# A change to a kernel

A Trainium2 kernel in raw Bass. Each change is traced through the code before it is run; then its result is given, and at the end why.

## The inputs

From the reference program:

~~~python
D_MODEL = 1024
BATCH = 1
SEQ = 1024
DEPTH = 1
CTX_LEN = 256
GRID_W = 64
MIX_WIDTH = D_MODEL
HY_WIDTH = MIX_WIDTH // 2
HG_WIDTH = MIX_WIDTH - HY_WIDTH
HG_HEADS = 4
HG_HEAD_DIM = HG_WIDTH // HG_HEADS
HY_ORDER = 2
HY_SHORT = 3
HY_BANDS = 16
HY_POS_DIM = 2 * HY_BANDS + 1
HY_FILTER_HIDDEN = 64
HY_DECAY_TARGET = 1e-2
HY_FAST_DECAY = 0.3
HY_SLOW_DECAY = 1.5
HY_WINDOW_SHIFT = 0.05
CHUNK = 64
N_EXPERTS = 16
CAPACITY_FACTOR = 2
EXPERT_FF = 2 * D_MODEL
IN_COLS = 3 * HY_WIDTH + 5 * HG_WIDTH
EPS = 1e-6
DEPTH_2 = 2
MIX_W = D_MODEL
FOURIER_W = MIX_W // 4
FOURIER_GROUPS = 4
FOURIER_GD = FOURIER_W // FOURIER_GROUPS
POOL_W = MIX_W // 4
POOL_WINDOWS = (2, 4, 8, 16)
POOL_GD = POOL_W // len(POOL_WINDOWS)
ATTN_W = MIX_W - FOURIER_W - POOL_W
QK_DIM = 64
V_DIM = 2 * QK_DIM
N_HEADS = ATTN_W // V_DIM
QK_W = N_HEADS * 2 * QK_DIM
Q_BLOCK = 128
ROPE_THETA = 10000.0
A_OFF = 0
B_OFF = A_OFF + FOURIER_W
Q_OFF = B_OFF + POOL_W
K_OFF = Q_OFF + QK_W
def setup_inputs(seed=0):
    out = dict(first_inputs(seed))
    for name, value in second_inputs(seed + 1).items():
        if name != "x":
            out[name + "_2"] = value
    return out
def setup_inputs(seed=0):
    import zlib
    import numpy as np
    out = dict(_drawn_inputs(seed))
    spreads = {}
    factors = {'ctx': 8.0,
     'c_ctx': 8.0,
     'hy_conv_b': 5.138,
     'hy_pos_b1': 3.801,
     'hy_freq1': 8.0,
     'hy_pos_b2': 3.218,
     'hy_freq2': 8.0,
     'hy_norm_g': 5.101,
     'hg_lb': 5.534,
     'hg_norm_g': 7.145,
     'norm2_g': 4.88,
     'ctx_2': 2.706,
     'norm_g_2': 4.217,
     'qk_norm_g_2': 8.0,
     'lam_vecs_2': 8.0,
     'subln_g_2': 7.177}
    for name, (base, spread) in spreads.items():
        noise = np.random.default_rng([zlib.crc32(name.encode()), seed]).standard_normal(out[name].shape)
        drawn = base * np.exp(spread * noise) if base else spread * noise
        out[name] = jnp.asarray(drawn.astype(out[name].dtype))
    for name, factor in factors.items():
        out[name] = (out[name] * factor).astype(out[name].dtype)
    return out
~~~

## The kernel

This version passes the check below. Parts that the changes do not touch are left out, as marked.

~~~python
import math
from contextlib import ExitStack, contextmanager
import concourse.bass as bass
import numpy as np
from concourse import mybir
F32 = mybir.dt.float32
F32R = mybir.dt.float32r
BF16 = mybir.dt.bfloat16
U32 = mybir.dt.uint32
ALU = mybir.AluOpType
ACT = mybir.ActivationFunctionType
AX = mybir.AxisListType.X
P = 128
D = 1024
KD = D // P
# ... lines 16 to 20 left out
BANK = 512
GRID = 64
# ... lines 23 to 25 left out
LEVELS = 7
HFF = 64
# ... lines 28 to 44 left out
        self.sem, self.n = sem, 0
# ... lines 46 to 51 left out
        self.sem, self.base = sem, 0
    def at(self, k):
        return self.base + 16 * k
    def close(self, k):
        self.base += 16 * k
class Core:
    def __init__(self, nc, io, tap):
        self.nc, self.io, self.tap = nc, io, tap
# ... lines 60 to 64 left out
        self.load = [Lane(self.sem(f"load_done_{i}")) for i in range(12)]
        self.store = [Lane(self.sem(f"store_done_{i}")) for i in range(8)]
        self.hstore = [Lane(self.sem(f"store_done_hw_{i}")) for i in range(8)]
    def sem(self, name):
        return self.stack.enter_context(self.nc.semaphore(name))
    def stored(self, eng, lanes):
        for lane in lanes:
            eng.wait_ge(lane.sem, lane.at(0))
    def dram(self, name, shape, dt=F32):
        kind = "ExternalOutput" if self.tap and name in self.tap else "Internal"
        return self.nc.dram_tensor(name, shape, dt, kind=kind).ap()
    def keep(self, name, shape, dt=F32):
        return self.stack.enter_context(self.nc.sbuf_tensor(name, shape, dt))
class Stage:
    def __init__(self, core, name):
        self.core, self.nc, self.name = core, core.nc, name
# ... lines 81 to 85 left out
    def sb(self, name, shape, dt=F32):
        return self.stack.enter_context(self.nc.sbuf_tensor(f"{self.name}_{name}", shape, dt))
# ... lines 88 to 90 left out
    def sem(self, name):
        core = self.core
        s = core.zeroed_sems.pop() if core.zeroed_sems else core.sem(f"stage_{core.n_stage_sems}_{self.name}_{name}")
        core.n_stage_sems += 1
        core.used_sems.append(s)
        return s
# ... lines 97 to 100 left out
        core = self.core
        mine, core.used_sems = core.used_sems, []
# ... lines 103 to 111 left out
VEC_A = [("c", 8), ("c_ctx", 8), ("c_2", 8), ("c_ctx_2", 8), ("norm1_g", 8), ("norm2_g", 8),
         ("norm_g_2", 16), ("hy_norm_g", 4), ("hg_norm_g", 1), ("hy_conv_w", 36), ("hy_conv_b", 12)]
VEC_B = [("hg_lb", 16), ("pool_scale_2", 4), ("subln_g_2", 2), ("ada_b", 48)]
VEC_C = [("hy_pos_b1", 1), ("hy_freq1", 1), ("hy_pos_b2", 1), ("hy_freq2", 1)]
class Parts:
    def __init__(self, st, name, shape):
        self.high, self.low = st.sb(name + "_high", shape, F32R), st.sb(name + "_low", shape, F32R)
# ... lines 119 to 121 left out
    nc.tensor.matmul(out, lhs[0], rhs[0], start=start, stop=False)
    nc.tensor.matmul(out, lhs[0], rhs[1], start=False, stop=False)
    return nc.tensor.matmul(out, lhs[1], rhs[0], start=False, stop=stop)
def offsets(vec):
    at, n = {}, 0
    for name, k in vec:
# ... lines 128 to 139 stand in the diff
        self.ss, self.rms = core.hy_rms[:, 0:2], core.hy_rms[:, 2:4]
        self.rooted = st.sem("first_rooted")
    def root_of(self, act, t):
        lane, count = self.lanes[t]
        act.wait_ge(lane.sem, lane.at(count))
        self.core.act(act, self.nc.scalar.activation(self.junk, self.x[t], ACT.Square, accum_out=self.ss[:, t:t + 1]))
        self.nc.scalar.activation(self.rms[:, t:t + 1], self.ss[:, t:t + 1], ACT.Sqrt, bias=self.core.eps[:, 0:1],
                                  scale=1.0 / D).then_inc(self.rooted, 1)
    def scale_by_root(self, dve, t):
        dve.wait_ge(self.rooted, t + 1)
        self.core.dve(dve, self.nc.vector.reciprocal(self.rms[:, t:t + 1], self.rms[:, t:t + 1]))
        self.core.dve(dve, self.nc.vector.tensor_scalar(self.x[t], self.x[t], self.rms[:, t:t + 1], None, ALU.mult))
def stage_mods(core, ahead_w, ahead_x, x):
    nc, io = core.nc, core.io
    groups = [("ada_w", 0, g) for g in range(4)]
# ... lines 155 to 162 stand in the diff
        w = [Parts(st, f"w{i}", [P, KD, BANK]) for i in range(RP)]
        lbmax, lbd = st.sb("lbmax", [P, 8]), st.sb("lbd", [P, 2, 8])
        lbe, lbs = st.sb("lbe", [P, 2, 8]), st.sb("lbs", [P, 8])
# ... lines 166 to 210 stand in the diff
                        last = nc.tensor.transpose(bank[1][:, o:o + 2], rows[i][:, s * P:(s + 1) * P],
                                                   core.ident[0:2, 0:2])
                    last.then_inc(turned, 1)
                for i in range(len(groups)):
                    for k in range(KD):
                        if k % (KD // 2) == 0:
                            pe.wait_ge(low, 1 + 2 * i + k // (KD // 2) + 1)
                        last = product(nc, bank[2 + i][0:2, :], silu[:, k:k + 9:8],
                                       w[i % RP][:, k, :], k == 0, k == KD - 1)
                    last.then_inc(w_used, 1)
                    if i:
                        to_columns(i - 1)
# ... lines 223 to 238 stand in the diff
                for t in range(2):
                    front.root_of(act, t)
# ... lines 241 to 254 stand in the diff
                core.dve(dve, nc.vector.tensor_tensor(core.lb[:, 0, :], lbe[:, 0, :], lbs[:, :], ALU.mult))
                core.dve(dve, nc.vector.tensor_tensor(core.lb[:, 1, :], lbe[:, 1, :], lbs[:, :], ALU.mult))
                dve.wait_ge(silu_done, 1)
                nc.vector.tensor_tensor(silu.low[:, :], silu_all[:, :], silu.high[:, :].bitcast(F32),
                                        ALU.subtract).then_inc(low, 1)
                def add_bias(i):
                    c = slice(i * BANK, (i + 1) * BANK)
                    dve.wait_ge(w_used, i + 1)
                    nc.vector.tensor_tensor(rows[i][:, :], bank[2 + i][0:2, :], bias[:, c], ALU.add
                                            ).then_inc(bias_added, 1)
                dve.wait_ge(biases, 16)
                for i in range(len(groups)):
                    for s, c in enumerate(halves):
# ... lines 268 to 274 left out
                add_bias(len(groups) - 1)
                dve.wait_ge(turned, len(groups))
                step(nc.vector.tensor_copy(core.mod1[:, 0:16, :], bank[1][:, 0:32].rearrange("p (c v) -> p c v", v=2)))
                for out, m, c0, v, g in (
                        (core.sc[0], core.mod1, 8, 0, AT_A["norm1_g"]), (core.sc[1], core.mod1, 8, 1, AT_A["norm1_g"])):
# ... lines 280 to 285 stand in the diff
def late_weights(core, i, k0, k1):
    l, g = LATE[i]
    return core.io["w_mod_2"][l, k0 * P:k1 * P, g * BANK:(g + 1) * BANK].rearrange("(k p) n -> p k n", p=P)
def late_rows(core, i):
    l, g = LATE[i]
    return core.mod_rows[1 + l][:, g * BANK:(g + 1) * BANK]
def late_product(core, out, raw, k):
    return core.nc.tensor.matmul(out, core.silu[:, 16 + k:16 + k + 9:8], raw, start=(k == 0), stop=(k == KD - 1))
class Vectors:
    FIRST, STEPS, SLOTS, DONE = 10, 4, 4, 6
    COLS, ROWS = (6, 7, 8, 9), (4, 5, 10, 11)
    def __init__(self, core, st, whole, x, junk):
        self.core, self.nc = core, core.nc
        self.jobs = [("col", g) for g in self.COLS] + [("row", g) for g in self.ROWS] + [("late", i) for i in range(LATE_EARLY)]
        self.N, self.NC, self.NR = len(self.jobs), len(self.COLS), len(self.ROWS)
        self.raw = [st.sb(f"vec{i}", [P, KD // 2, BANK]) for i in range(self.SLOTS)]
# ... lines 302 to 304 left out
        self.bias = [x[1 + r // 2][0:2, r % 2 * BANK:(r % 2 + 1) * BANK] for r in range(4)]
        self.bias_of = [(x[1 + i][0:2, 0:D], self.ROWS[2 * i]) for i in range(2)]
        self.loaded = [st.dma_sem(f"vec_loaded{i}") for i in range(self.SLOTS)]
        (self.half_used, self.summed, self.finished, self.biased, self.copied, self.picks, self.biases) = (
            st.sem(k) for k in ("vec_half_used", "vec_summed", "vec_finished", "vec_biased", "vec_copied", "vec_picks", "vec_biases"))
# ... lines 310 to 316 left out
        j, half = divmod(h, 2)
# ... lines 318 to 322 left out
        src = (late_weights(self.core, g, k, k + KD // 2) if kind == "late" else
               self.core.io["ada_w"][0, k * P:(k + KD // 2) * P, g * BANK:(g + 1) * BANK].rearrange("(k p) n -> p k n", p=P))
        pool.dma_start(self.raw[h % self.SLOTS][:, :, :], src).then_inc(self.loaded[h % self.SLOTS], 16)
    def load_biases(self, sp):
        for to, g in self.bias_of:
            sp.dma_start(to, self.core.io["ada_b"][0][g * BANK:(g + 2) * BANK].partition_broadcast(2)).then_inc(self.biases, 16)
    def add(self, dve, q):
        j, c = divmod(q, self.STEPS)
        kind, _ = self.jobs[j]
# ... lines 332 to 353 left out
        kind, _ = self.jobs[j]
# ... lines 355 to 374 left out
    def columns(self, dve):
        core, c0 = self.core, 4 * self.COLS[0]
# ... lines 377 to 386 left out
    def add_bias(self, dve, j):
        r = j - self.NC
        dve.wait_ge(self.finished, j + 1)
        if r == 0:
            dve.wait_ge(self.biases, 32)
        self.reuse_row(dve, r)
        self.nc.vector.tensor_tensor(self.rows[r % 2], self.row_bank[r % 2][0:2, :], self.bias[r], ALU.add).then_inc(self.biased, 1)
# ... lines 394 to 411 left out
    def close(self):
        for r in range(2):
            self.kept[r].close((self.N - self.NC) // 2)
# ... lines 415 to 417 left out
        self.core, self.nc = core, core.nc
        self.N = len(LATE) - LATE_MID
        self.raw = [t.rearrange("p (k n) -> p k n", n=BANK) for t in x]
        self.acc = [[t[:, v * BANK:(v + 1) * BANK] for v in range(2)] for t in whole]
        self.rows = [t[0:2, 0:BANK] for t in spent]
        self.bank = banks
        self.high, self.low = ([t[:, 4 * v:4 * v + 4, :].rearrange("p h t -> p (h t)") for v in range(2)] for t in staged)
# ... lines 425 to 476 left out
        to = self.bank[j % 2][0:2, :]
# ... lines 478 to 496 left out
class Waves:
    LOAD, LAYER, BEND, WRAP, SINE, KEEP = 10, (12, 17), (13, 18), (14, 19), (15, 20), 22
    def __init__(self, core, st, x):
        self.core, self.nc = core, core.nc
# ... lines 501 to 505 left out
        io = self.core.io
# ... lines 507 to 535 left out
    def keep(self, sp):
        sp.wait_ge(self.sines, 2)
        sp.dma_start(self.core.hy_wave, self.wave).then_inc(self.kept, 16)
class LateMods:
    RING, ROWS, N = 2, 2, LATE_MID
    def __init__(self, core, st, rows):
        self.core, self.nc = core, core.nc
        self.raw = [st.sb(f"raw{i}", [P, KD, BANK]) for i in range(self.RING)]
        self.rows = rows
        self.bank = st.banks(2)
        self.done, self.copied = (core.sem(f"late_{k}") for k in ("product", "rows_copied"))
        self.lane, self.kept = core.load[9:9 + self.RING], core.hstore[0:self.ROWS]
    def load(self, sp, j):
        if j >= self.RING:
            sp.wait_ge(self.done, j - self.RING + 1)
        sp.dma_start(self.raw[j % self.RING][:, :, :], late_weights(self.core, LATE_EARLY + j, 0, KD)
                     ).then_inc(self.lane[j % self.RING].sem, 16)
    def products(self, pe, j, k0=0, k1=KD):
        if k0 == 0:
            if j >= 2:
                pe.wait_ge(self.copied, j - 1)
            pe.wait_ge(self.lane[j % self.RING].sem, self.lane[j % self.RING].at(j // self.RING + 1))
# ... lines 558 to 573 left out
    def close(self):
        for r in range(self.RING):
            self.lane[r].close(len(range(r, self.N - LATE_EARLY, self.RING)))
        for r in range(self.ROWS):
            self.kept[r].close(len(range(r, self.N - LATE_EARLY, self.ROWS)))
def stage_front(core, name, segs, order, groups, rope=None, space=None, late=None, given=None, follow=False, mod=None,
                ahead=None, filter_inputs=None, vectors=False):
    nc, io = core.nc, core.io
    tiles = [None] * (NT + NC_)
    for src, sc, sh, t0 in segs:
# ... lines 584 to 588 left out
    N, G = len(jobs), len(groups)
    first, final = {}, {}
    for i, (g, _) in enumerate(jobs):
# ... lines 592 to 607 left out
    with Stage(core, name) as st:
# ... lines 609 to 630 left out
        bank = st.banks(8)
        (rms_done, xn_done, turned, out_a, out_v, split, done, copied_a, copied_v, high, low, w_free) = (
            st.sem(k) for k in ("rms", "xn", "turned", "out_a", "out_v", "split", "product", "copied_a", "copied_v",
                                "high", "low", "w_free"))
# ... lines 635 to 655 left out
        if late is not None:
            cols = core.mod2[late]
# ... lines 658 to 670 left out
        def x_loaded(eng, t):
            lane, count = x_lane(t)
            eng.wait_ge(lane.sem, lane.at(count))
# ... lines 674 to 685 left out
        with st.block() as block:
            @block.sync
            def _(sp):
# ... lines 689 to 698 left out
                if space:
                    sp.dma_start(gain1, io["final_g"].partition_broadcast(P)).then_inc(gain1_loaded, 16)
                for t in range(2, 4):
                    load_x(t)
                if R:
# ... lines 704 to 706 left out
                    sp.dma_start(gain[:, :, :], rope.partition_broadcast(P)).then_inc(inputs, 16)
# ... lines 708 to 767 left out
            def _(pool):
# ... lines 769 to 806 left out
                def keep(t):
                    pool.wait_ge(rescaled, t - FIRST + 1)
                    pool.dma_start(core.x2[(t - FIRST) * P:(t - FIRST + 1) * P, :], x2[t % 2]).then_inc(core.store[t % 2].sem, 16)
# ... lines 810 to 834 left out
            def _(act):
                def measure_first(t):
# ... lines 837 to 840 left out
                    nc.scalar.activation(rms1[:, t:t + 1], ss1[:, t:t + 1], ACT.Sqrt, bias=core.eps[:, 0:1],
                                         scale=1.0 / D).then_inc(rooted1, 1)
                def measure(t):
# ... lines 844 to 850 left out
                    nc.scalar.activation(rms[:, t:t + 1], ss[:, t:t + 1], ACT.Sqrt, bias=core.eps[:, 0:1],
                                         scale=1.0 / D).then_inc(rms_done, 1)
# ... lines 853 to 949 left out
            def _(pe):
# ... lines 951 to 997 left out
                for i in range(-2, N + 4):
                    if i == -2 and late is not None:
                        pe.wait_ge(mod_whole, 1)
                        nc.tensor.transpose(bank[3][:, 0:48], mod_row, core.ident[0:48, 0:48]).then_inc(mod_turned, 1)
# ... lines 1002 to 1160 left out
HY_RAW, HY_EARLY = 2, 3
# ... lines 1162 to 1165 left out
        self.raw = [rest[:, i * SEQ:(i + 1) * SEQ] for i in range(HY_RAW)]
# ... lines 1167 to 1175 left out
def load_hyena_raw(core, sp, i):
    raw, lane = hyena_raw(core, i)
# ... lines 1178 to 1180 left out
    nc, raw = core.nc, hyena_raw(core, i)[0]
# ... lines 1182 to 1187 left out
    half = SEQ // 2
# ... lines 1189 to 1194 left out
def stage_filter(core, name="filter"):
    nc, io = core.nc, core.io
# ... lines 1197 to 1208 left out
    with Stage(core, name) as st:
# ... lines 1210 to 1221 left out
        half = [st.sb(f"even_odd{i}", [P, HY]) for i in range(2)]
# ... lines 1223 to 1226 left out
        bank = st.banks(8)
# ... lines 1228 to 1232 left out
        core.hyena_start = start = HyenaStart(core)
# ... lines 1234 to 1241 left out
        with st.block() as block:
# ... lines 1243 to 1432 left out
            def _(dve):
# ... lines 1434 to 1503 left out
                for q in range(4, 2 * NQ):
# ... lines 1505 to 1519 left out
                    if c is not None:
                        lane = core.load[c % HY_RAW]
# ... lines 1522 to 1533 left out
class HgrnHead:
    def __init__(self, region):
        flat = lambda a, n: region[:, a:a + n]
# ... lines 1537 to 1545 left out
    for to, s in ((r0, d), (c, 1 - d)):
# ... lines 1547 to 1551 left out
    for to, s in ((r0, d), (c, 1 - d)):
# ... lines 1553 to 1556 left out
    return nc.scalar.activation(z, z, ACT.Identity, bias=lb0, scale=lb1)
# ... lines 1558 to 1563 left out
def stage_hyena(core, name="hyena"):
    nc, io = core.nc, core.io
    CH, TH = HY // P, SEQ // 2
    HB, FT, UN = BANK // 2, TH // P, 2 * TH // P
    RAW, RSP = 3, 2
    HELPED = range(CH + 2, 3 * CH)
    with Stage(core, name) as st:
# ... lines 1571 to 1575 left out
        at = [0]
# ... lines 1577 to 1591 left out
        bank = st.banks(8)
# ... lines 1593 to 1620 left out
        with st.block() as block:
            @block.sync
            def _(sp):
# ... lines 1624 to 1626 left out
                for i in range(HY_EARLY + 1, 3 * CH):
                    if i in tables:
                        src, dst, loaded = tables[i]
# ... lines 1630 to 1641 left out
            def _(pool):
                for o in range(2):
# ... lines 1644 to 1654 left out
                    for f in range(FT):
                        F, Q = o * FT + f, o * (FT - 1) + f
# ... lines 1657 to 1679 left out
            def _(act):
# ... lines 1681 to 1708 left out
                def side_term(i, r):
                    w0, b0 = AT_A["hy_conv_w"], AT_A["hy_conv_b"]
                    if r == 0:
                        lane, count = raw_lane(i)
# ... lines 1713 to 1903 left out
            def _(dve):
                step = lambda ins: core.dve(dve, ins)
                def conv(i):
                    lane, count = raw_lane(i)
# ... lines 1908 to 1926 left out
                def sum_products(o, f):
                    n, F = UN * o + 2 * f, o * FT + f
                    a, b, e = slots(o, f)
                    lane, t = core.load[4 + F % RSP], term[F % 2]
# ... lines 1931 to 2045 left out
def stage_hgrn(core, name="hgrn"):
    nc, io = core.nc, core.io
    H, TL, UT = HG_HEADS, NT + NC_, NT // 2
# ... lines 2049 to 2051 left out
    NSB = -(-2 * STEPS // SB)
    PAIRS, RING = NT // 2, 4
# ... lines 2054 to 2058 left out
        core.out_raw = out_st.sb("raw", [P, 4, BANK])[:, :, :]
        core.out_y = tuple(out_st.sb(k, [P, 4, P], F32R)[:, :, :] for k in ("y_high", "y_low"))
        core.out_split = split_high[:, :, :], out_st.sb("split_low", [P, 4, BANK], F32R)[:, :, :]
    with Stage(core, name) as st:
# ... lines 2063 to 2072 left out
        C = [head.c] + [st.sb(f"c{i}", [P, 2 * TOK])[:, :] for i in (1, 2)]
        tree = st.sb("tree", [P, 3 * TOK])[:, :]
        st.sb("gap1", [P, 32])
        core.out_w = st.sb("out_w", [P, 4, BANK])
# ... lines 2077 to 2079 left out
        core.out_first = out_o, out_g
        core.out_hyena = head.out_hyena.rearrange("p (k t) -> p k t", t=P)
        core.out_early, core.out_piece = st.dma_sem("out_early"), st.dma_sem("out_piece")
        bank = st.banks(8)
# ... lines 2084 to 2098 left out
        def final(h, d, array, t):
            flat = now(h, LEVELS) if t % 2 == (d + array) % 2 else C[h % 3]
# ... lines 2101 to 2117 left out
        with st.block() as block:
# ... lines 2119 to 2169 left out
            def _(act):
# ... lines 2171 to 2210 left out
                def block_copy(h, half, j):
# ... lines 2212 to 2214 left out
                    width = 1 << j
# ... lines 2216 to 2295 left out
            def _(pe):
# ... lines 2297 to 2346 left out
                def state(h, k):
# ... lines 2348 to 2352 left out
                    if before >= 0 and not (h == H - 1 and k == 1):
                        h0, k0 = divmod(before, NSB)
# ... lines 2355 to 2505 left out
def stage_mix_norm(core, raw, yo, hT, logits, name="mixout"):
    nc, io = core.nc, core.io
    H = HG_HEADS
    WP = 4
    RY, RX = 3, 4
    with Stage(core, name) as st:
# ... lines 2512 to 2522 left out
        w1_high, _, w1_low = piece("w1_high"), piece("split_high"), piece("w1_low")
# ... lines 2524 to 2530 left out
        bank = st.banks(7)
        routing, routed, hyena_rest = st.sem("routing"), st.sem("routed"), st.sem("hyena_rest")
        hyena, gain, rooted, silu, gated, turned, placed, done, added, w_high, w_low, y_high, y_low = (
# ... lines 2534 to 2791 left out
        which, part = divmod(r, 2)
        w = core.io["exp_w3" if which else "exp_w1"][0][e]
        src = w[part * BANK:(part + 1) * BANK, side * D:(side + 1) * D]
    else:
        q = i - 2 * FG
        src = core.io["exp_w2"][0][e][q * BANK:(q + 1) * BANK, :]
    sp.dma_start(raw[n % len(raw)][:, :].rearrange("p (k n) -> p k n", n=D), src.rearrange("(k p) n -> p k n", p=P)
                 ).then_inc(core.load[n % len(raw)].sem, 16)
def stage_router(core, scores, raw, late, first, name="router"):
    nc, io = core.nc, core.io
# ... lines 2802 to 2815 left out
        bank = st.banks(4)
# ... lines 2817 to 2993 left out
def stage_moe(core, raw, yo, first, late, follow, following_x, name="moe"):
    nc, io = core.nc, core.io
    RW, RP = len(raw), 3
    with Stage(core, name) as st:
# ... lines 2998 to 3000 left out
        bank = st.banks(8)
# ... lines 3002 to 3004 left out
        high, low, xplaced = first.high, first.low, first.xplaced
# ... lines 3006 to 3010 left out
        core.last_scatter = last_scatter
        (gain, w_used, silu, hidden, hturn, hhigh, hplaced, yout) = (
            st.sem(k) for k in ("gain", "w_used", "silu", "hidden",
                                "h_turned", "h_high", "h_placed", "y_out"))
# ... lines 3015 to 3017 left out
        with st.block() as block:
            @block.sync
            def _(sp):
                sp.dma_start(g2, core.mod_rows[0][0, 5 * D:6 * D].partition_broadcast(P)).then_inc(gain, 16)
# ... lines 3022 to 3059 left out
            def _(pe):
# ... lines 3061 to 3070 left out
                def up_piece(e, i):
# ... lines 3072 to 3074 left out
                    if part == 0 and n:
                        if which:
                            pe.wait_ge(hidden, 2 * n)
                        else:
                            pe.wait_ge(silu, 2 * n)
# ... lines 3080 to 3086 left out
                    last.then_inc(w_used, 1)
# ... lines 3088 to 3097 left out
                def down(e, q):
# ... lines 3099 to 3110 left out
                    last.then_inc(w_used, 1)
# ... lines 3112 to 3130 left out
            def _(act):
                def split_high(u):
# ... lines 3133 to 3135 left out
                    if u >= RP:
                        act.wait_ge(w_used, u - RP + 1)
# ... lines 3138 to 3156 left out
                for e in range(E):
                    for i in range(UNITS):
# ... lines 3159 to 3162 left out
                        if i == 1 or i == 5:
                            act.wait_ge(w_used, e * UNITS + i + 1)
                            for f in range(i // 4 * 2, i // 4 * 2 + 2):
# ... lines 3166 to 3170 left out
                                nc.scalar.activation(sa[n % 2][:, :], bank[n % 2][:, :], ACT.Silu).then_inc(silu, 1)
# ... lines 3172 to 3176 left out
            def _(dve):
# ... lines 3178 to 3190 left out
                def result(e):
                    dve.wait_ge(w_used, (e + 1) * UNITS)
# ... lines 3193 to 3201 left out
                for e in range(E):
                    for i in range(UNITS):
# ... lines 3204 to 3206 left out
                        if i == 3 or i == 7:
                            dve.wait_ge(w_used, e * UNITS + i + 1)
                            for f in range(i // 4 * 2, i // 4 * 2 + 2):
                                n = e * FG + f
                                dve.wait_ge(silu, n + 1)
# ... lines 3212 to 3225 left out
def load_first_head(core, sp):
    for m in range(2):
        for dst, src in zip(core.head_parts, (core.q_parts, core.k_high, core.k_low)):
            sp.dma_start(dst[:, m, :].bitcast(F32), src[m, :, :]).then_inc(core.load[2 + m].sem, 16)
    sp.dma_start(core.head_v[:, :, :], core.v_tok[:, 0:P].rearrange("(t p) c -> p t c", p=P)).then_inc(core.load[0].sem, 16)
def stage_attend(core, l, tiles_q, y_att, ahead, name):
    nc, io = core.nc, core.io
    TL = NT + NC_
    items = [(h, t, 0 if t < NT else NT, TL) for h in range(HEADS2) for t in tiles_q]
    N = len(items)
    LAG, PAIR = 3, 2
    groups = [(h, h * len(tiles_q) + t) for h in range(HEADS2) for t in range(0, len(tiles_q), PAIR)]
# ... lines 3238 to 3249 left out
    with Stage(core, name) as st:
# ... lines 3251 to 3260 left out
        scored, bounded, exped, inverted, scaled, mixed, turned, placed, odone, ocopied, vectors, lsum, lexp, lam = (
# ... lines 3262 to 3264 left out
        with st.block() as block:
            @block.sync
            def _(sp):
                def load_head(h):
                    if h >= 2:
                        sp.wait_ge(scored, 2 * (h - 1) * nq)
                    for m in range(2):
                        lane = core.load[2 + 2 * (h % 2) + m]
                        for dst, src in ((q_parts, core.q_parts), (k_high, core.k_high), (k_low, core.k_low)):
                            sp.dma_start(dst[h % 2][:, m, :].bitcast(F32), src[2 * h + m, :, :]).then_inc(lane.sem, 16)
                core.stored(sp, core.hstore[0:8])
                sp.dma_start(lv[:, :, :], io["lam_vecs_2"][l].partition_broadcast(P)).then_inc(vectors, 16)
                for h in range(HEADS2):
# ... lines 3278 to 3284 left out
                    if h == 1:
                        for dst, src, lane in ahead:
                            sp.dma_start(dst, src).then_inc(core.load[lane].sem, 16)
            @block.tensor
            def _(pe):
                def score(i, m):
                    h, t, k0, k1 = items[i]
                    hb, tok = h % 2, slice(t * P, (t + 1) * P)
                    if i % nq == 0:
                        lane = core.load[2 + 2 * hb + m]
                        pe.wait_ge(lane.sem, lane.at(3 * (h // 2 + 1)))
# ... lines 3296 to 3316 left out
                def values(i, s):
# ... lines 3318 to 3322 left out
                    k0, n = items[i0][2], blocks(i0)
# ... lines 3324 to 3344 left out
            def _(act):
                def exps(i, m):
# ... lines 3347 to 3350 left out
                    nc.scalar.activation(p[i % (LAG + 1)][m][:, 0:n], scores[m][:, 0:n], ACT.Exp,
                                         bias=nb[:, i, m:m + 1], accum_out=sums[:, i, m:m + 1]).then_inc(exped, 1)
# ... lines 3353 to 3383 left out
            def _(dve):
# ... lines 3385 to 3395 left out
                def lam_products():
                    dve.wait_ge(vectors, 16)
# ... lines 3398 to 3428 left out
def load_out_weights(core, sp, l, raw, p, to=None):
    half, part = divmod(p, 2)
# ... lines 3431 to 3433 left out
def stage_mix2(core, l, segs, a, tab, first_u, y_att, y_mix, raw, name):
    nc, io = core.nc, core.io
    TL = sum(n for _, n in segs)
    W = TL * P
    RQ = 4
    with Stage(core, name) as st:
        eo = [st.sb(f"eo{i}", [P, 2, QUARTER]) for i in range(2)]
        tabc = [st.sb(f"tabc{i}", [P, NC_, CTX]) for i in range(2)]
        F = [[st.sb(f"f{cs}{c}", [P, W]) for c in range(2)] for cs in range(2)]
# ... lines 3443 to 3455 left out
        bank = st.banks(8)
        loaded_u = [st.dma_sem(f"loaded_u{i}") for i in range(len(u))]
        edges_loaded, padded, combined = st.sem("edges_loaded"), st.sem("padded"), st.sem("combined")
        (ones_set, small, zeroed, ctx_tables, mdone, mcopied, fdone, fcopied, pool_done, normed,
         silu, rooted, inverted, squared, summed, spread, product_done, placed) = (st.sem(k) for k in (
# ... lines 3461 to 3465 left out
        cols = [(c, min(BANK, W - c)) for c in range(0, W, BANK)]
# ... lines 3467 to 3474 left out
        with st.block() as block:
            @block.sync
            def _(sp):
# ... lines 3478 to 3497 left out
                for pos in range(2, KD):
                    k = gates[pos]
                    if pos >= 3:
                        was = pos - 3
                        sp.wait_ge(normed if was < 4 else placed, (was % 4 + 1) * len(cols))
# ... lines 3503 to 3594 left out
            def _(act):
                def open_gate(pos):
                    g = gate[pos % 3][:, :]
                    act.wait_ge(core.load[pos % 3].sem, core.load[pos % 3].at(pos // 3 + 1))
                    nc.scalar.activation(g, g, ACT.Silu).then_inc(silu, 1)
# ... lines 3600 to 3634 left out
            def _(dve):
# ... lines 3636 to 3641 left out
                def norm(m):
                    hd, (c0, n) = m // len(cols), cols[m % len(cols)]
                    dve.wait_ge(spread, m + 1)
                    dve.wait_ge(silu, hd + 1)
# ... lines 3646 to 3687 left out
                for i, (kind, c, c0, n) in enumerate(pjobs):
                    k = 2 * kind + c
                    dve.wait_ge(product_done, i + 1)
                    dve.wait_ge(silu, 4 + k + 1)
# ... lines 3692 to 3704 left out
def stage_out2(core, l, halves, raw, space, rows, following, following_x, name):
    nc, io = core.nc, core.io
    n_tiles = len(rows)
    WP = 4
    RY = 3
    with Stage(core, name) as st:
# ... lines 3711 to 3722 left out
        bank = st.banks(8)
        gates, done, scaled, added, w_high, w_low, y_high, y_low = (st.sem(k) for k in (
            "gates", "product", "scaled", "added", "w_high", "w_low", "y_high", "y_low"))
        with st.block() as block:
            @block.sync
            def _(sp):
# ... lines 3729 to 3734 left out
                sp.dma_start(gate_bias[:, :], io["b_mod_2"][l, 2 * D:3 * D].partition_broadcast(P)).then_inc(gates, 16)
# ... lines 3736 to 3747 left out
            pieces = [(p, s) for p in range(WP) for s in range(2 if p else 4)]
# ... lines 3749 to 3815 left out
            def _(pool):
                def low(t):
                    for j in range(2):
                        pool.wait_ge(y_high, 2 * t + j + 1)
                        c = slice(4 * j, 4 * j + 4)
                        nc.gpsimd.tensor_tensor(y[t % RY].low[:, c, :], halves[j][:, :, t * P:(t + 1) * P],
                                                y[t % RY].high[:, c, :].bitcast(F32), ALU.subtract).then_inc(y_low, 1)
                low(0)
                for t, (_, dst, _) in enumerate(rows):
# ... lines 3825 to 3827 left out
                    pool.dma_start(dst, out[t % 3][:, :]).then_inc(core.store[t % 3].sem, 16)
# ... lines 3829 to 3831 left out
            core.load[3 + j].close(1 + j)
        for j in range(3):
            core.load[j].close(len(range(j, n_tiles, 3)))
            core.store[j].close(len(range(j, n_tiles, 3)))
def build_program(nc, io, out, tap=None, upto=99):
# ... lines 3837 to 3844 stand in the diff
        core.sc = [core.keep(f"sc{i}", [P, 8]) for i in range(7)]
        core.eps, core.silu = core.keep("eps", [P, 1]), core.keep("silu", [P, 32])
        core.head0 = core.keep("head0", [P, 2, HG_HEADS])
        core.hy_gain = core.keep("hy_gain", [P, 2, HY // P])
        core.hy_rms, core.hy_rstd = core.keep("hy_rms", [P, NT]), core.keep("hy_rstd", [P, NT])
        core.moe_idx, core.moe_gate = core.keep("moe_idx", [P, E], U32), core.keep("moe_gate", [P, E])
        core.mod_rows = [core.dram("mod_rows1", [2, 48 * P]), core.dram("mod_rows2", [2, 24 * P]),
                         core.dram("mod_rows3", [2, 24 * P])]
# ... lines 3853 to 3855 left out
def run_first(core, out):
    io = core.io
    core.hy_wave = core.dram("hy_wave", [HFF, SEQ])
    with Stage(core, "first") as st:
        raw, x = st.sb("raw", [P, KD, BANK]), [st.sb(f"x{i}", [P, D]) for i in range(4)]
# ... lines 3861 to 3867 left out
def run_first_projection(core, given):
    io = core.io
    win, (wave, w0, w1, skips) = given
    core.filter_in = win, wave, [w[:, :].rearrange("p (s c) -> p s c", s=2) for w in (w0, w1)], [
        skips[:, o * HY:(o + 1) * HY] for o in range(2)]
    def filter_inputs(sp):
# ... lines 3874 to 3879 left out
        for o in range(2):
            sp.dma_start(core.filter_in[3][o], io["hy_bias"][0][o].partition_broadcast(P)).then_inc(core.load[10].sem, 16)
        sp.dma_start(win[:, :, :], io["t_window"].rearrange("(j p) c -> p j c", p=P)).then_inc(core.load[11].sem, 16)
    core.proj_t = core.dram("proj_t", [24 * P, TOK])
    core.vg = core.dram("vg", [TOK, 2 * BANK])
    m = core.mod1
    groups = []
    for src, dst, tiles in ((4, 0, NT + NC_), (7, 1, NT)):
# ... lines 3888 to 3890 left out
    for src, dst, ctx in ((0, 0, False), (1, 1, False), (2, 2, False), (3, 3, False), (5, 4, True), (6, 5, True)):
# ... lines 3892 to 3901 left out
    core.spectra = core.dram("spectra", [2, 2, SEQ, HY])
    stage_filter(core)
def run_hyena(core, out):
    core.mix_t = core.dram("mix_t", [D, SEQ])
    stage_hyena(core)
def run_hgrn(core, out):
    core.hg_o = core.dram("hg_o", [SEQ, HG_HEADS * P])
# ... lines 3909 to 3922 left out
def run_moe(core, out):
# ... lines 3924 to 3931 left out
    with Stage(core, "moe_w") as sw:
# ... lines 3933 to 3942 left out
        def vectors(sp):
# ... lines 3944 to 3972 left out
def load_mod_rows(core, sp, l, to):
    row, bias = to
# ... lines 3975 to 3978 left out
def run_second_front(core, l, space=None, given=None, ahead=None, mod=None):
# ... lines 3980 to 3995 left out
    groups = [(w[:, 3 * BANK:4 * BANK], [("tok", t, 0, BANK, core.v_tok[t * P:(t + 1) * P, :]) for t in order])]
# ... lines 3997 to 4009 left out
def run_second(core, out, l):
# ... lines 4011 to 4019 left out
    TL = NT + nctx
    with Stage(core, name + "_y") as sy:
# ... lines 4022 to 4036 left out
        dst = (core.x3, core.ctx3) if l == 0 else (out[0], None)
# ... lines 4038 to 4055 left out
def tables():
# ... lines 4057 to 4097 left out
    rows, cols = np.arange(SEQ) // GRID, np.arange(SEQ) % GRID
# ... lines 4099 to 4101 left out
    t["t_rope_sin"] = np.concatenate([-np.sin(ar), np.sin(ar), -np.sin(ac), np.sin(ac)], axis=1)
    for n, c_name, s_name, f in ((SEQ, "t_tok_cos", "t_tok_sin", 1.0), (CTX, "t_ctx_cos", "t_ctx_sin", 2.0)):
        turn = np.outer(np.arange(n), np.arange(n)) % n * (2 * math.pi / n)
        t[c_name], t[s_name] = f * np.cos(turn), f * np.sin(turn)
# ... lines 4106 to 4108 left out
    turn = np.outer(np.arange(64), np.arange(64)) % 64 * (2 * math.pi / 64)
    t["t_dim_cos"] = np.kron(np.eye(2), np.cos(turn)) / 256
    t["t_dim_sin"] = np.kron(np.eye(2), np.sin(turn)) / 256
    pos_ = np.concatenate([np.arange(EDGE), SEQ - EDGE + np.arange(EDGE)])
    c = np.stack([w * (1.0 / (np.minimum(pos_ + w // 2 - 1, SEQ - 1) - np.maximum(pos_ - w // 2, 0) + 1)).astype(f32)
                  for w in POOLS])
    t["t_pool_edges"] = np.repeat(c, 64, axis=0).reshape(2, P, 2 * EDGE).transpose(1, 0, 2).reshape(P, 4 * EDGE)
    out = {k: np.ascontiguousarray(v, dtype=np.float32) for k, v in t.items()}
    return out
def kernel(**inputs):
    import concourse.bacc as bacc
# ... lines 4120 to 4126 stand in the diff
    build_program(nc, io, out)
    r = run_bass_kernel_spmd(nc, [{"in_" + k: a for k, a in arrays.items()}], core_ids=[0])
    return r.results[0]["out_x"]
~~~

## The check

Each version is built for the chip and then run in the instruction-level simulator with its race detector on. The run must end, and the outputs must be finite and agree with the reference within bounds. A version can fail by a data race, a semaphore race, a deadlock, NaN or inf, wrong values, a read of memory that it has not written, or a refusal by the build. The simulator fills memory that was never written with NaN and refuses most reads of bytes that still belong to an earlier tile.

## Change 1, to the kernel above

~~~diff
--- before.py
+++ after.py
@@ -128,12 +128,17 @@
         at[name] = n
         n += k
     return at, n
+PACKED = [name for name, _ in VEC_A + VEC_B + VEC_C if name != "ada_b"]
 AT_A, N_A = offsets(VEC_A)
 AT_B, N_B = offsets(VEC_B)
-def as_rows(ap, width):
-    s = " ".join(f"a{i}" for i in range(len(ap.shape)))
-    flat = ap.rearrange(f"{s} -> ({s})")
-    return flat.rearrange("(r w) -> r w", w=width)
+def vector_columns(arrays):
+    cols = np.zeros((P, N_A + N_B + 4), np.float32)
+    at = 0
+    for vec, width in ((VEC_A, P), (VEC_B, P), (VEC_C, HFF)):
+        for name, k in vec:
+            cols[0:width, at:at + k] = arrays[name].reshape(k, width).T
+            at += k
+    return cols
 class FirstTiles:
     def __init__(self, core, st, x, junk, lanes):
         self.core, self.nc, self.x, self.junk, self.lanes = core, core.nc, x, junk, lanes
@@ -155,8 +160,6 @@
     RING = len(groups)
     RP = 2
     with Stage(core, "mods") as st:
-        rows_a, rows_b = st.sb("rows_a", [N_A, P]), st.sb("rows_b", [N_B, P])
-        rows_c = st.sb("rows_c", [4, HFF])
         nc_ = len(groups) * BANK
         silu_all, silu = core.silu, Parts(st, "silu", [P, 32])
         raw = [st.sb(f"raw{i}", [P, KD, BANK]) for i in range(RING)]
@@ -166,45 +169,39 @@
         rows = [st.sb(f"rows{i}", [2, BANK]) for i in range(len(groups))]
         bias = st.sb("bias", [2, nc_])
         bank = st.banks(8)
-        vecs, columns, silu_done, mods_done = (st.sem(x) for x in ("vecs", "columns", "silu", "mods"))
-        cols_copied, w_used, bias_added = (st.sem(x) for x in ("cols_copied", "w_used", "bias_added"))
+        vecs, ident, silu_done, mods_done = (st.sem(x) for x in ("vecs", "ident", "silu", "mods"))
+        lb_less, w_used, bias_added = (st.sem(x) for x in ("lb_less", "w_used", "bias_added"))
         high, low = st.sem("high"), st.sem("low")
         halves = [slice(0, KD // 2), slice(KD // 2, KD)]
         biases, turned, eps_set = st.sem("biases"), st.sem("turned"), st.sem("eps")
         front = FirstTiles(core, st, [t[:, :] for t in x[0:2]], raw[0][:, 0:2, :].rearrange("p k n -> p (k n)"),
-                           [(core.load[i], 2) for i in range(2)])
-        loads = []
-        for dst, vec, width in ((rows_a, VEC_A, P), (rows_b, VEC_B, P), (rows_c, VEC_C, HFF)):
-            r = 0
-            for name, k in vec:
-                loads.append((dst[r:r + k, :], as_rows(io[name], width)))
-                r += k
+                           [(core.load[i], 1) for i in range(2)])
+        pieces = [(i, KD // 2 * s, KD // 2 * (s + 1), core.load[8 + 2 * i + s]) for i in range(2) for s in range(2)]
+        pieces += [(i, 0, KD, core.load[i]) for i in range(2, RING)]
+        landed = {(i, end): lane for i, k0, k1, lane in pieces for end in range(k0 + KD // 2, k1 + 1, KD // 2)}
         with st.block() as block:
             @block.sync
             def _(sp):
-                sp.dma_start(core.ident[:, :], io["t_ident"]).then_inc(vecs, 16)
-                for dst, src in loads:
-                    sp.dma_start(dst, src).then_inc(vecs, 16)
-                sp.dma_start(bias[:, :], io["ada_b"][0][0:nc_].partition_broadcast(2)).then_inc(biases, 16)
-                for i, (name, l, g) in enumerate(groups):
-                    sp.dma_start(raw[i][:, :, :],
-                                 io[name][l, :, g * BANK:(g + 1) * BANK].rearrange("(k p) n -> p k n", p=P)
-                                 ).then_inc(core.load[i].sem, 16)
+                sp.dma_start(core.cols[:, :], io["vectors"]).then_inc(vecs, 16)
+                for i, k0, k1, lane in pieces:
+                    name, l, g = groups[i]
+                    sp.dma_start(raw[i][:, k0:k1, :],
+                                 io[name][l, k0 * P:k1 * P, g * BANK:(g + 1) * BANK].rearrange("(k p) n -> p k n", p=P)
+                                 ).then_inc(lane.sem, 16)
+                    if (i, k1) == (0, KD):
+                        sp.dma_start(core.ident[:, :], io["t_ident"]).then_inc(ident, 16)
+                        sp.dma_start(bias[:, :], io["ada_b"][0][0:nc_].partition_broadcast(2)).then_inc(biases, 16)
+                for i in range(2):
+                    ahead_x(sp, i)
                 ahead_w(sp)
-                for i in range(2):
-                    sp.wait_ge(low, 2 * i + 2)
-                    ahead_x(sp, i)
             @block.gpsimd
             def _(pool):
                 nc.gpsimd.memset(core.eps[:, :], EPS).then_inc(eps_set, 1)
             @block.tensor
             def _(pe):
-                pe.wait_ge(vecs, 16 * (1 + len(loads)))
-                nc.tensor.transpose(bank[0][:, 0:N_A], rows_a[:, :], core.ident[0:N_A, 0:N_A])
-                nc.tensor.transpose(bank[0][:, P:P + N_B], rows_b[:, :], core.ident[0:N_B, 0:N_B])
-                nc.tensor.transpose(bank[0][0:HFF, 2 * P:2 * P + 4], rows_c[:, :],
-                                    core.ident[0:4, 0:4]).then_inc(columns, 1)
                 def to_columns(i):
+                    if i == 0:
+                        pe.wait_ge(ident, 16)
                     pe.wait_ge(bias_added, i + 1)
                     for s in range(4):
                         o = 2 * (4 * i + s)
@@ -223,16 +220,17 @@
                 to_columns(len(groups) - 1)
             @block.scalar
             def _(act):
-                act.wait_ge(cols_copied, 1)
+                act.wait_ge(vecs, 16)
                 core.act(act, nc.scalar.activation(silu_all[:, :], core.col_a[:, 0:32], ACT.Silu))
                 nc.scalar.activation(silu.high[:, :], silu_all[:, :], ACT.Copy).then_inc(silu_done, 1)
-                act.wait_ge(cols_copied, 2)
+                act.wait_ge(lb_less, 1)
                 nc.scalar.activation(lbe[:, :, :], lbd[:, :, :], ACT.Exp).then_inc(mods_done, 1)
                 for i in range(len(groups)):
-                    act.wait_ge(core.load[i].sem, core.load[i].at(1))
                     if i >= RP:
                         act.wait_ge(w_used, i - RP + 1)
                     for c in halves:
+                        lane = landed[i, c.stop]
+                        act.wait_ge(lane.sem, lane.at(1))
                         nc.scalar.activation(w[i % RP].high[:, c, :], raw[i][:, c, :], ACT.Copy).then_inc(high, 1)
                 act.wait_ge(eps_set, 1)
                 act.wait_ge(low, 2)
@@ -241,14 +239,11 @@
             @block.vector
             def _(dve):
                 step = lambda ins: core.dve(dve, ins)
-                dve.wait_ge(columns, 1)
-                core.dve(dve, nc.vector.tensor_copy(core.col_b[:, :], bank[0][:, P:P + N_B]))
-                core.dve(dve, nc.vector.tensor_copy(core.col_c[:, :], bank[0][0:HFF, 2 * P:2 * P + 4]))
-                nc.vector.tensor_copy(core.col_a[:, :], bank[0][:, 0:N_A]).then_inc(cols_copied, 1)
+                dve.wait_ge(vecs, 16)
                 lb = core.col_b[:, AT_B["hg_lb"]:AT_B["hg_lb"] + 16].rearrange("p (l c) -> p l c", l=2)
                 core.dve(dve, nc.vector.tensor_tensor(lbmax[:, :], lb[:, 0, :], lb[:, 1, :], ALU.max))
                 nc.vector.tensor_tensor(lbd[:, :, :], lb, lbmax[:, :].unsqueeze(1).to_broadcast([P, 2, 8]),
-                                        ALU.subtract).then_inc(cols_copied, 1)
+                                        ALU.subtract).then_inc(lb_less, 1)
                 dve.wait_ge(mods_done, 1)
                 core.dve(dve, nc.vector.tensor_tensor(lbs[:, :], lbe[:, 0, :], lbe[:, 1, :], ALU.add))
                 core.dve(dve, nc.vector.reciprocal(lbs[:, :], lbs[:, :]))
@@ -280,6 +275,8 @@
                     core.dve(dve, nc.vector.scalar_tensor_tensor(out[:, :], m[:, c0:c0 + 8, v], 1.0,
                                                                  core.col_a[:, g:g + 8], ALU.add, ALU.mult))
         for i in range(RING):
+            core.load[8 + i].close(1)
+        for i in range(2, RING):
             core.load[i].close(1)
 LATE = [(l, g) for l in range(2) for g in range(6)]
 LATE_EARLY, LATE_MID = 4, 6
@@ -3837,8 +3834,9 @@
     core = Core(nc, io, tap)
     with core.stack:
         core.ident = core.keep("ident", [P, P])
-        core.col_a, core.col_b = core.keep("col_a", [P, N_A]), core.keep("col_b", [P, N_B])
-        core.col_c = core.keep("col_c", [HFF, 4])
+        core.cols = core.keep("cols", [P, N_A + N_B + 4])
+        core.col_a, core.col_b = core.cols[:, 0:N_A], core.cols[:, N_A:N_A + N_B]
+        core.col_c = core.cols[0:HFF, N_A + N_B:N_A + N_B + 4]
         core.lb = core.keep("lb", [P, 2, 8])
         core.mod1 = core.keep("mod1", [P, 48, 2])
         core.mod2 = [core.keep(f"mod2_{l}", [P, 24, 2]) for l in range(2)]
@@ -4120,7 +4118,9 @@
     from concourse.bass_utils import run_bass_kernel_spmd
     nc = bacc.Bacc("TRN2", target_bir_lowering=False, num_devices=1)
     arrays = {k: np.ascontiguousarray(v) for k, v in inputs.items()}
+    arrays["vectors"] = vector_columns(arrays)
     arrays.update(tables())
+    arrays = {k: v for k, v in arrays.items() if k not in PACKED}
     io = {k: nc.dram_tensor("in_" + k, a.shape, mybir.dt.from_np(a.dtype), kind="ExternalInput").ap()
           for k, a in arrays.items()}
     out = nc.dram_tensor("out_x", (1, SEQ, D), F32, kind="ExternalOutput").ap()
~~~

### Trace

1. The hunks in order.
- Helpers: `as_rows` goes; `PACKED` and `vector_columns` arrive, building a host array of shape [P, N_A + N_B + 4].
- Stage buffers: `rows_a`, `rows_b` and `rows_c` leave the SBUF of "mods".
- Semaphores: `columns` and `cols_copied` become `ident` and `lb_less`. The front lanes' count goes from 2 to 1. `pieces` uses lanes 8 to 11 for groups 0 and 1 and lanes 2 and 3 for groups 2 and 3. `landed` maps halves to lanes.
- Sync queue: one `vectors` load, split raw loads, `ident` and `bias` in mid-stream, then `ahead_x` with no wait, then `ahead_w`.
- Tensor queue: three transposes into bank 0 go, and a wait on `ident` arrives.
- Scalar queue: waits on `vecs`, `lb_less` and a lane per half.
- Vector queue: three copies out of bank 0 go, and a wait on `vecs` arrives.
- Closes: lanes 8 to 11 and lanes 2 and 3.
- `build_program`: `core.cols`, with `col_a`, `col_b` and `col_c` as views. `kernel`: adds `vectors` and drops the packed names.

2. Layout of the packed array. N_A = 8·4 + 8 + 8 + 16 + 4 + 1 + 36 + 12 = 117. N_B = 16 + 4 + 2 + 48 = 70. The width is 191. `at` runs on through the three lists, so A takes 0 to 116, B 117 to 186 and C 187 to 190. The views are `[:, 0:N_A]`, `[:, N_A:N_A + N_B]` and `[0:HFF, N_A + N_B:N_A + N_B + 4]`, the same bounds. For a name with k rows, old row r held flat elements r·width onward, and the transpose put row r in column r. `reshape(k, width).T` gives that same column. For C the width is 64, and rows 64 to 127 of those columns hold the zeros of `np.zeros`. No NaN enters.

3. Do any reads miss their DRAM input now? `PACKED` holds every vector name but `ada_b`. The printed direct reads are `io["ada_b"]`, `final_g`, `lam_vecs_2`, `b_mod_2`, `hy_bias`, weights and tables, none of them packed. `arrays["vectors"]` is built before the filter, so its sources are present, and `"vectors"` is not itself packed. Some `io[...]` uses lie in omitted lines and cannot be tested, as is also true for uses of `as_rows`. Nothing printed still uses either.

4. Who writes `cols` before its first reads? Sync issues `sp.dma_start(core.cols[:, :], io["vectors"]).then_inc(vecs, 16)`. It is the only increment of `vecs`. Scalar waits `act.wait_ge(vecs, 16)` before reading `col_a[:, 0:32]`; Vector waits the same before `lb`. The Trainium skill's DMA page says the full 16 means all data has landed, so both reads are ordered. The late read of `core.col_a[:, g:g + 8]` is on Vector behind that same wait. All other columns come from that one DMA. The operands are fp32 SBUF views with partition start 0, legal for both engines.

5. The softmax chain. Vector writes `lbmax` through `core.dve`, then `lbd` with `.then_inc(lb_less, 1)`. Scalar waits `lb_less` 1 and writes `lbe` with `mods_done`; Vector waits `mods_done` 1. Old `cols_copied` reached 2 at this same instruction; the first of its two increments belonged to the removed copy. `silu_all` is written through `core.act`, then `silu.high` increments `silu_done`, and Vector waits for that before `silu.low`. In this chain Scalar needs Vector only for `lb_less`, which Vector reaches after `vecs` alone, so no cycle exists in it.

6. The removed PE block carried the only `vecs` wait on PE, and that covered `ident`. Does a transpose now read `ident` early? The first transpose is in `to_columns(0)`, which begins `pe.wait_ge(ident, 16)`. Sync issues that load when `(i, k1) == (0, KD)`, which occurs once, at piece (0, 4, 8). Later calls follow on the PE queue. The products read `silu` and `w`, guarded by `low`. Bank 0 has no reader left in the printed lines of the stage.

7. Raw loads by hand. `pieces` = (0,0,4,L8), (0,4,8,L9), (1,0,4,L10), (1,4,8,L11), (2,0,8,L2), (3,0,8,L3). For (0,0,4), `range(4, 5, 4)` gives 4; for (0,4,8), `range(8, 9, 4)` gives 8; for (2,0,8), `range(4, 9, 4)` gives 4 and 8. The stops of `halves` are 4 and 8, so all eight keys exist. Source rows 512 to 1023 rearranged with p = 128 give k = 4 against `raw[i][:, 4:8, :]`, so the shapes match.

8. Scalar trips. Group 0: lane 8 at 16, half 0 copied, `high` 1; lane 9 at 16, half 1, `high` 2. Group 2: `w_used` 1, then lane 2 at 16 twice. Group 3: `w_used` 2, lane 3. Each lane gets one increment from these loads, so no wait can be met by part of two of them. The Vector lines producing `low` are left out; if they wait on `high`, they are ordered after the lane wait through Scalar.

9. Does removing `sp.wait_ge(low, 2 * i + 2)` before `ahead_x` expose something? Two things could need it: the bytes of `x[i]` and the semaphore of lane i. `x` comes from `st.sb(f"x{i}", [P, D])` in the outer stage "first", apart from the mods tensors, and only `FirstTiles` touches it in the mods code shown. The lane had carried `raw[i]` first, with a wait at 16, so a second load in flight could have filled that count. The DMA page warns of exactly this sharing. Now lanes 0 and 1 carry no raw piece. The front waits `lane.at(1)` = 16, matching one x load per lane: the old 2 was one raw plus one x load.

10. The junk buffer `raw[0][:, 0:2, :]` is overwritten by Square after `act.wait_ge(low, 2)`. `low` 1 is `silu.low`, `low` 2 is group 0's first half, so Vector has finished with k = 0 to 3. The DMA still possibly in flight for group 0 writes k = 4 to 7, and Scalar itself waited on lane 9 before reaching this point. Disjoint and ordered.

11. Lane books. Lanes 2, 3 and 8 to 11 get 16 and `close(1)` each. Lanes 0 and 1 formerly had 16 closed here plus 16 from x left for later; now there is only the x load and base stays 0. A later `lane.at(count)` with count 1 gives 16 instead of 32, and the semaphore holds 16 instead of 32. Printed users of lanes 9 to 11, `LateMods` and `filter_inputs`, go through Sync; `LateMods` waits with `at` and would see the raised base.

12. Could `ahead_w` share a lane with the new pieces? Its body is in the omitted lines of `run_first`. If it used one of lanes 8 to 11, its increment and the piece's would be in flight together, meeting `at(1)` early. The printed lines show no such use, but this stays unverified.

13. Space and semaphores. The persistent columns take 191·4 = 764 bytes before and after, and the stage loses three row buffers. The count of stage semaphores is equal (two out, two in). `ident` takes Sync DMA increments from `st.sem`, alone on that semaphore. Bias is still loaded on `biases`, which Vector waits at 16.

14. Weighing. No printed access lacks an order, no count is off, and no value moves. The riskiest new access is the x load issued without waiting; it closes on `pieces` having left lanes 0 and 1 and on `[(core.load[i], 1) for i in range(2)]`. The remaining doubt is the hidden lane of `ahead_w` and hidden uses of dropped inputs. The forecast is a pass.

Verdict before the run: it passes the check (chance of passing: 88 in 100).

### Result

The version passed the check. It also gave the right result on a Trainium2 chip.

## Why change 1 passed

A near version failed with a semaphore race:

~~~text
SemaphoreRace: Activation (I-208) waits for semaphore $103 load_done_0 >= 16, which can be met by SP (I-53) (incremented it to 16) and also by SP (I-63) (incremented it to 32): on hardware the wait may pass after either.
~~~

From that version to this one:

~~~diff
--- before.py
+++ after.py
@@ -176,16 +176,18 @@
         biases, turned, eps_set = st.sem("biases"), st.sem("turned"), st.sem("eps")
         front = FirstTiles(core, st, [t[:, :] for t in x[0:2]], raw[0][:, 0:2, :].rearrange("p k n -> p (k n)"),
-                           [(core.load[i], 2) for i in range(2)])
+                           [(core.load[i], 1) for i in range(2)])
+        pieces = [(i, KD // 2 * s, KD // 2 * (s + 1), core.load[8 + 2 * i + s]) for i in range(2) for s in range(2)]
+        pieces += [(i, 0, KD, core.load[i]) for i in range(2, RING)]
+        landed = {(i, end): lane for i, k0, k1, lane in pieces for end in range(k0 + KD // 2, k1 + 1, KD // 2)}
         with st.block() as block:
             @block.sync
             def _(sp):
                 sp.dma_start(core.cols[:, :], io["vectors"]).then_inc(vecs, 16)
-                for i, (name, l, g) in enumerate(groups):
-                    for s, c in enumerate(halves):
-                        half = slice(s * D // 2, (s + 1) * D // 2)
-                        sp.dma_start(raw[i][:, c, :],
-                                     io[name][l, half, g * BANK:(g + 1) * BANK].rearrange("(k p) n -> p k n", p=P)
-                                     ).then_inc(core.load[8 * s + i].sem, 16)
-                    if i == 0:
+                for i, k0, k1, lane in pieces:
+                    name, l, g = groups[i]
+                    sp.dma_start(raw[i][:, k0:k1, :],
+                                 io[name][l, k0 * P:k1 * P, g * BANK:(g + 1) * BANK].rearrange("(k p) n -> p k n", p=P)
+                                 ).then_inc(lane.sem, 16)
+                    if (i, k1) == (0, KD):
                         sp.dma_start(core.ident[:, :], io["t_ident"]).then_inc(ident, 16)
                         sp.dma_start(bias[:, :], io["ada_b"][0][0:nc_].partition_broadcast(2)).then_inc(biases, 16)
@@ -227,6 +229,7 @@
                     if i >= RP:
                         act.wait_ge(w_used, i - RP + 1)
-                    for s, c in enumerate(halves):
-                        act.wait_ge(core.load[8 * s + i].sem, core.load[8 * s + i].at(1))
+                    for c in halves:
+                        lane = landed[i, c.stop]
+                        act.wait_ge(lane.sem, lane.at(1))
                         nc.scalar.activation(w[i % RP].high[:, c, :], raw[i][:, c, :], ACT.Copy).then_inc(high, 1)
                 act.wait_ge(eps_set, 1)
@@ -273,6 +276,7 @@
                                                                  core.col_a[:, g:g + 8], ALU.add, ALU.mult))
         for i in range(RING):
+            core.load[8 + i].close(1)
+        for i in range(2, RING):
             core.load[i].close(1)
-            core.load[8 + i].close(1)
 LATE = [(l, g) for l in range(2) for g in range(6)]
 LATE_EARLY, LATE_MID = 4, 6
~~~

The easiest place to break is `ahead_x(sp, i)`, which Sync now issues without the former `sp.wait_ge(low, 2 * i + 2)`. That wait had held each x load until Vector had signalled the first half of `raw[i]` (`low` 1 is `silu.low`, and `low` 2 * i + 2 is that half), so the earlier increment on lane i had already been consumed.

The passing version removes the shared count. `pieces` puts groups 0 and 1 on `core.load[8 + 2 * i + s]`, lanes 8 to 11, and groups 2 and 3 on lanes 2 and 3. The front then waits with `(core.load[i], 1)`, so 16 on lane 0 or 1 can mean only the x load.

The near version used `core.load[8 * s + i].sem`, so group 0's first half and the x load both incremented lane 0, with the front waiting for count 2. The message shows Activation waiting for `load_done_0 >= 16` while SP I-53 makes 16 and I-63 makes 32. I-53 is likely the first half of `raw[0]` and I-63 the load from `ahead_x`.

The message gives the checker's rule: one wait must not be satisfiable also by an increment that it did not count and that is ordered neither after the wait nor after the increments it counted. The DMA page gives the chip's reason: two DMAs in flight on one semaphore can fill the count before the first has landed. The near version on a chip: not run.

The trace in hindsight. The forecast was right. Step 9 decided it: "a second load in flight could have filled that count", closed by lanes 0 and 1 carrying no raw piece and by `lane.at(1)` = 16. Recounted: 117 + 70 + 4 = 191 columns, 764 bytes; four half pieces plus two whole ones give eight keys in `landed`.

Steps 3, 8, 10 and 12 leaned on left-out lines: hidden input reads, Vector's waits before `low`, and the lanes of `ahead_w`. Step 9 took one x load on lane i from the front's count, since the body of `ahead_x` is not printed. The result settles these doubts for the checker: no semaphore race, missing input or wrong value appeared. The chip's right result is separate evidence.

To carry over. When a wait before a DMA issue is removed, list every other DMA that increments the same semaphore, and check that no wait for an earlier one can be filled by the newly early one; also check that the final count and the closes match the new lane assignment.
